# A change to a kernel

A Trainium2 kernel in raw Bass. Each change is traced through the code before it is run; then its result is given, and at the end why.

## The inputs

From the reference program:

~~~python
D_MODEL = 1024
BATCH = 1
SEQ = 128
DEPTH = 1
DEC_BATCH = 1
DEC_SEQ = 512
PAST_LEN = 128
GRID_W = 64
Q_BLOCK = 128
RMS_EPS = 1e-6
ROPE_THETA = 10000.0
N_MOD = 6
H_A = 8
KV_A = 2
HD_A = 128
H_B = 8
Q_LORA = 256
KV_LORA = 128
NOPE_B = 128
ROPE_B = 64
VD_B = 128
N_EXPERTS = 64
TOP_K = 8
N_GROUPS = 8
TOPK_GROUPS = 4
D_EXPERT = 256
D_SHARED = 256
ROUTED_SCALE = 2.5
EXPERT_BLOCK = 128
IN_SIZES = (H_A * HD_A, KV_A * HD_A, KV_A * HD_A, Q_LORA, KV_LORA, ROPE_B, D_MODEL, D_MODEL)
D_IN = H_A * HD_A + 2 * KV_A * HD_A + Q_LORA + KV_LORA + ROPE_B + 2 * D_MODEL
kernel_name = 'hybrid_gqa_mla_moe_diffusion_step'
~~~

The reference program's inputs, by name, type and shape:

~~~text
x_prompt: float32 [1, 128, 1024]
x_sample: float32 [1, 512, 1024]
c: float32 [1, 1024]
cache_gqa_k: float32 [1, 1, 2, 128, 128]
cache_gqa_v: float32 [1, 1, 2, 128, 128]
cache_mla_ckv: float32 [1, 1, 128, 128]
cache_mla_krope: float32 [1, 1, 128, 64]
c_ctx: float32 [1024]
w_mod: float32 [1, 1024, 6144]
b_mod: float32 [1, 6144]
norm1_g: float32 [1, 1024]
norm2_g: float32 [1, 1024]
w_in: float32 [1, 1024, 4032]
gqa_qn: float32 [1, 128]
gqa_kn: float32 [1, 128]
mla_qa_g: float32 [1, 256]
mla_kva_g: float32 [1, 128]
w_qb: float32 [1, 256, 1536]
w_kvb: float32 [1, 128, 2048]
mla_qn_nope: float32 [1, 128]
mla_qn_rope: float32 [1, 64]
mla_kn_nope: float32 [1, 128]
mla_kn_rope: float32 [1, 64]
w_oa: float32 [1, 1024, 1024]
w_ob: float32 [1, 1024, 1024]
w_out: float32 [1, 1024, 1024]
w_router: float32 [1, 1024, 64]
router_bias: float32 [1, 64]
w_e1: float32 [1, 64, 1024, 256]
w_e3: float32 [1, 64, 1024, 256]
w_e2: float32 [1, 64, 256, 1024]
w_s1: float32 [1, 1024, 256]
w_s3: float32 [1, 1024, 256]
w_s2: float32 [1, 256, 1024]
~~~

## The kernel

This version passes the check below. Parts that the changes do not touch are left out, as marked.

~~~python
from contextlib import ExitStack
import numpy as np
import concourse.bass as bass
from concourse import mybir
F32 = mybir.dt.float32
F32R = mybir.dt.float32r
I32 = mybir.dt.int32
ALU = mybir.AluOpType
ACT = mybir.ActivationFunctionType
AX_X = mybir.AxisListType.X
AX_XY = mybir.AxisListType.XY
P = 128
D = 1024
SEQ, LAT, PAST = 128, 512, 128
TOK = SEQ + LAT
NT = TOK // P
KT = D // P
# ... lines 18 to 21 left out
HA, KVA, HD = 8, 2, 128
# ... lines 23 to 25 left out
NE, TOPK, NG, TOPG = 64, 8, 8, 4
FE = 256
ROUTED_SCALE = 2.5
BIG = 1e30
OVF = TOK * TOPK // P
NBLK = NE + OVF
RING = 4
# ... lines 33 to 42 left out
    def at(self, off, *shape, rows=P):
        n = int(np.prod(shape))
        t, base = (self.tensors[0], 0) if off < self.border else (self.tensors[1], self.border)
        v = t[0:rows, off - base:off - base + n]
        if len(shape) == 2:
            v = v.rearrange("p (a b) -> p a b", a=shape[0])
        if len(shape) == 3:
            v = v.rearrange("p (a b c) -> p a b c", a=shape[0], b=shape[1])
        return v
# ... lines 52 to 55 left out
def build(nc, I, O, S, ctx):
    def sb(name, shape, dt=F32):
        return ctx.enter_context(nc.sbuf_tensor(name, shape, dt))
    def sem(name):
        return ctx.enter_context(nc.semaphore(name))
    M_H, M_OA, M_OB, M_R, M_SC, M_TB = 0, 5120, 10240, 15360, 31744, 40320
    M_END = M_TB + 9728
    mem_at = -(-nc.sbuf_base // 32) * 32
    mem = Mem(sb("mem_h", [P, M_OA]), sb("mem", [P, M_END - M_OA]), M_OA)
# ... lines 65 to 67 left out
    ident = sb("ident", [P, P])
    cols = sb("cols", [P, 84])
    modc = sb("modc", [P, 16, 2])
    small = sb("small", [P, 128])
    nhalf = sb("nhalf", [P, 16])
    psum = ctx.enter_context(nc.psum_tensor("psum", [P, 4096], F32))
    def bank(b, n=1):
        return psum[:, b * 512:(b + n) * 512]
# ... lines 76 to 115 left out
    rows = mem.at(M_SC + 5120, 128, rows=84)
# ... lines 117 to 127 left out
    class Chain:
        def __init__(self, eng, s, n=0):
            self.eng, self.s, self.n = eng, s, n
        def __call__(self, ins):
            self.n = self.n + 1
            ins.then_inc(self.s, 1)
            self.eng.wait_ge(self.s, self.n)
    with nc.Block() as block:
# ... lines 136 to 184 left out
        def _(act):
# ... lines 186 to 196 left out
            for t in range(NT):
                y = min(t, 1)
                act.wait_ge(s_xT, t + 1)
                for k in range(4, 8):
                    ins = act.activation(hT[:, k, t * P:(t + 1) * P],
# ... lines 202 to 205 left out
        def _(dve):
# ... lines 207 to 224 left out
            for t in range(NT):
                y = min(t, 1)
                dve.wait_ge(s_xT, t + 1)
                for k in range(4):
                    ins = dve.tensor_scalar(hT[:, k, t * P:(t + 1) * P],
# ... lines 230 to 332 left out
    with nc.Block() as block:
# ... lines 334 to 357 left out
        def _(pe):
# ... lines 359 to 376 left out
            def turn(i):
                pe.wait_ge(s_zn, i + 1)
                if i >= 2:
                    pe.wait_ge(s_ze, i - 1)
                    if remainder_of(i - 2):
                        pe.wait_ge(s_zl, remainder_of(i - 2))
                kind = CHUNKS[UNITS[i][0]][0]
                src = out_rows(i)
                for j in range({"q": 4, "kv": 2, "lat": 4}[kind]):
                    tr = pe.transpose(bank(4 + i % 2)[:, j * P:(j + 1) * P], src[:, j * P:(j + 1) * P], ident[:, :])
                tr.then_inc(s_zT, 1)
# ... lines 388 to 402 left out
        def _(act):
# ... lines 404 to 426 left out
            def untangle(i):
# ... lines 428 to 431 left out
                if kind == "q":
                    h = 4 * (c // 3)
                    ins = act.activation(qT[:, h:h + 4, t * P:(t + 1) * P], ps.rearrange("p (h t) -> p h t", h=4),
                                         ACT.Copy)
                elif kind == "kv":
                    ins = take_keys(ps, key_col(t))
                else:
# ... lines 439 to 441 left out
                    ins = take_latent(ps, key_col(t))
# ... lines 443 to 480 left out
        def _(dve):
# ... lines 482 to 486 left out
            def over(g, w):
# ... lines 488 to 493 left out
            def sums(i):
# ... lines 495 to 497 left out
                if kind == "lat":
                    for j, (a, w) in enumerate(((0, QL), (256, KVL), (384, ROPE))):
                        ins = dve.tensor_reduce(ss[:, j:j + 1], q[:, a:a + w], AX_X, ALU.add)
# ... lines 501 to 506 left out
            def apply(i):
# ... lines 508 to 532 left out
                for a, b in ((0, h), (h, 0)):
                    ins = dve.tensor_tensor(r3[:, :, a:a + h], n3[:, :, b:b + h],
# ... lines 535 to 537 left out
            def lows(ps, col, keys, rope):
                if keys:
                    ins = dve.tensor_tensor(kLoA[:, :, col:col + P], ps[:, 0:256].rearrange("p (g t) -> p g t", g=KVA),
                                            kHiA[:, :, col:col + P].bitcast(F32), ALU.subtract)
                if rope:
                    ins = dve.tensor_tensor(krLo[:, col:col + P], ps[:, 3 * P:4 * P],
# ... lines 544 to 599 left out
    def attend(kind, oT, q_of, k_of, v_of, at):
# ... lines 601 to 625 left out
        with nc.Block() as block:
# ... lines 627 to 814 left out
            else:
                @block.gpsimd
                def _(pool):
                    def split(h):
# ... lines 819 to 823 left out
                        pool.tensor_tensor(ql, qT[:, h, :], qh.bitcast(F32), ALU.subtract).then_inc(s["ql"], 1)
# ... lines 825 to 827 left out
                    def rotate(t):
                        def over(v, w):
# ... lines 830 to 841 left out
                        pool.tensor_tensor(rc, rn, over(CqB[:, t, :], ROPE), ALU.mult).then_inc(s["rx"], 1)
# ... lines 843 to 864 left out
            def _(dve):
# ... lines 866 to 876 left out
                def remainder(h):
# ... lines 878 to 880 left out
                    dve.scalar_tensor_tensor(out=two(ql), in0=pQ, scalar=qk_gain, in1=two(qh.bitcast(F32)),
                                             op0=ALU.mult, op1=ALU.subtract).then_inc(s["ql"], 1)
                def rope_remainder(h):
                    low = q_of(h)[2][ROPE:P, :]
                    dve.wait_ge(s["qe"], 2 * h)
                    dve.tensor_tensor(low, pZ[ROPE:P, 0:TOK], low.bitcast(F32), ALU.subtract).then_inc(s["ql"], 1)
                def row_sums(t):
                    dve.wait_ge(s["rq"], t + 1)
                    dve.tensor_reduce(rss, rsq, AX_X, ALU.add).then_inc(s["rd"], 1)
                    dve.wait_ge(s["rd"], t + 1)
                    dve.tensor_scalar(rss, rss, 1.0 / ROPE, EPS, ALU.mult, ALU.add).then_inc(s["rm"], 1)
                def maximum(n):
                    t = TILES[n][1]
                    dve.wait_ge(s["S"], n + 1)
# ... lines 895 to 964 left out
    with nc.Block() as block:
        @block.tensor
        def _(pe):
# ... lines 968 to 975 left out
            def turn(h):
                pe.wait_ge(sk["kn"], h + 1)
                if h:
                    pe.wait_ge(sk["e"], h)
                else:
                    pe.wait_ge(sk["q_ms"], 1)
                for kt in range(NK):
                    tr = pe.transpose(pKT[:, kt * P:(kt + 1) * P], kn[h % 2][:, kt * P:(kt + 1) * P], ident[:, :])
                tr.then_inc(sk["T"], 1)
# ... lines 985 to 1041 left out
        def _(dve):
# ... lines 1043 to 1048 left out
            def norm(h):
                dve.wait_ge(sk["rs"], h + 1)
                dve.wait_ge(sk["v"], h + 1)
                dve.tensor_tensor(kn[h % 2].rearrange("p (k d) -> p k d", k=NK), pKV[h % 2][:, :, 0:NOPE],
                                  krs[h % 2].unsqueeze(2).to_broadcast([P, NK, NOPE]), ALU.mult).then_inc(sk["kn"], 1)
# ... lines 1054 to 1059 left out
            dve.scalar_tensor_tensor(out=halved(qB[0][1]), in0=pQ0, scalar=qk_gain, in1=halved(qB[0][0].bitcast(F32)),
                                     op0=ALU.mult, op1=ALU.subtract).then_inc(sk["q_l"], 1)
# ... lines 1062 to 1086 left out
    HALF = TOK // 2
# ... lines 1088 to 1099 left out
    part = [mem.at(M_TB + 6784 + HALF * f, HALF) for f in range(2)]
# ... lines 1101 to 1104 left out
    with nc.Block() as block:
# ... lines 1106 to 1113 left out
        def _(sp):
            def load_mod(c, b):
                if not (isinstance(c, int) and c < 2):
                    sp.wait_ge(sg["ma"], c - 1)
                sp.dma_start(wmh[b], w_mod_v[:, :, bass.ds(c * MC + 2 * D, MC)]).then_inc(s_wmh[b], 16)
                sp.dma_start(brow[b][0:1, :], I["b_mod"][:, bass.ds(c * MC + 2 * D, MC)]).then_inc(s_wmh[b], 16)
            def load(phase, c, j, b):
# ... lines 1121 to 1126 left out
                for q, (w, o) in enumerate((((w_in_v, C_GA), (w_oa_v, 0)), ((w_in_v, C_GB), (w_ob_v, 0)))[phase]):
                    sp.dma_start(wraw[b][:, q], w[:, :, bass.ds(j * P + o, P)]).then_inc(s_mw[b], 16)
# ... lines 1129 to 1168 left out
        def _(act):
# ... lines 1170 to 1185 left out
            def store_mod(c, b):
                act.wait_ge(sg["mo"], c)
                act.dma_start(S["mod_rows"][:, bass.ds(c * MC - MC, MC)], mrow[1 - b]).then_inc(s_mrow[1 - b], 16)
            def do(phase, c, j, b, last=False):
# ... lines 1190 to 1200 left out
                for f in range(2):
                    ins = act.activation(sig[f], bank(4 * b + f)[:, 0:HALF], ACT.Sigmoid)
                ins.then_inc(sg["sig"], 1)
# ... lines 1204 to 1217 left out
        def _(pool):
            def weights_lo(phase, c, j, b):
                if isinstance(c, int) and c == 0:
                    return
                for q in range(2):
                    pool.wait_ge(sg["wh"], 2 * c + q - 1)
                    pool.tensor_tensor(wlo[b][:, q, :, :], wraw[b][:, q], whi[b][:, q, :, :].bitcast(F32),
                                       ALU.subtract).then_inc(sg["wl"], 1)
            over_chunks(pool, weights_lo)
        @block.vector
        def _(dve):
            def rows_lo(n, hi, lo, raw):
                for k in range(KT):
                    dve.wait_ge(sg["xh"], 8 * n + k + 1)
                    dve.tensor_tensor(lo[:, k, :], raw[:, k, :], hi[:, k, :].bitcast(F32), ALU.subtract).then_inc(sg["xl"], 1)
            def accumulate(c, b):
                dve.wait_ge(s_wmh[b], 16 * c + 32 - 16 * b)
                for k in range(KT):
                    for y in range(2):
                        if k:
                            dve.wait_ge(sg["mac"], 16 * c + 2 * k + y - 1)
                        ins = dve.scalar_tensor_tensor(out=macc[b][y], in0=wmh[b][:, k, :],
# ... lines 1240 to 1242 left out
                        ins.then_inc(sg["mac"], 1)
                dve.wait_ge(sg["mac"], 16 * c + 16)
                dve.sem_inc(sg["ma"], 1)
            def combine(phase, c, j, b):
# ... lines 1247 to 1253 left out
                for f in range(2):
# ... lines 1255 to 1258 left out
                    else:
                        dve.tensor_tensor(part[f], sig[f], y, ALU.mult).then_inc(sg["x"], 1)
                if phase == 1:
                    dve.wait_ge(sg["x"], 2 * c - 14)
                    for f in range(2):
                        m = mT[:, bass.ds(j, 1), f * HALF:(f + 1) * HALF].rearrange("p a t -> p (a t)")
                        dve.tensor_tensor(m, m, part[f], ALU.add).then_inc(sg["m"], 1)
# ... lines 1266 to 1271 left out
    h2T = hT
# ... lines 1273 to 1278 left out
    sc = mem.at(M_OB + 3584, NT, NE)
    RS1, RS2 = small[:, 0:1], small[:, 1:2]
    sel = mem.at(M_OB + 3904, NT, NE)
    wn = mem.at(M_OB + 4224, NT, NE)
    rsc = mem.at(M_OB + 4544, 576)
# ... lines 1284 to 1287 left out
    tri, ones = cst[:, 0:128], cst[:, 128:256]
    enum, gtri, pnum = cst[:, 256:320], cst[:, 320:384], cst[:, 384:385]
    triX, triI = cst[0:NE, 385:449], cst[0:NE, 449:513]
    recs = mem.at(M_SC + 8192, NT * TOPK, 4).bitcast(I32)
    kidx = mem.at(M_SC + 8352, NT * TOPK).bitcast(I32)
    tabs = mem.at(M_TB + 9288, NBLK + RING + 1, 4).bitcast(I32)
    SLOT = (1, 0, 3, 2)
    w13 = [mem.at(M_R + 6144 * SLOT[u], 2, KT, FE) for u in range(RING)]
    w2 = [mem.at(M_R + 6144 * SLOT[u] + 4096, 2, D) for u in range(RING)]
    gainb = mem.at(M_SC + 2048, D)
    SH = RING - 1
    s_cst = sem("s_cst")
    s_rec = sem("s_rec")
    s_tin = sem("s_tin")
    s_tz = sem("s_tz")
    s_shw = sem("s_shw")
    s_sel = sem("s_sel")
# ... lines 1305 to 1311 left out
    sr = {n: sem(f"s_r_{n}") for n in names}
    sh = {n: sem(f"s_sh_{n}") for n in ("h", "si", "g", "T", "te", "y", "ye")}
    def shared_up(pe, t, out):
        for k in range(KT):
            mm = pe.matmul(out.rearrange("p (a n) -> p a n", a=2), h2T[:, k, t * P:(t + 1) * P],
# ... lines 1317 to 1323 stand in the diff
        dve.wait_ge(sr["sc"], t + 1)
        chain(dve.tensor_tensor(bia, sc[:, t, :], rbias, ALU.add))
        for g in range(NG):
            ins = dve.max(gm8[:, g, :], bia[:, g * 8:g * 8 + 8])
        chain(ins)
        chain(dve.tensor_tensor(gs.unsqueeze(2), gm8[:, :, 0:1], gm8[:, :, 1:2], ALU.add))
        other = gs.unsqueeze(1).to_broadcast([P, NG, NG])
        own = gs.unsqueeze(2).to_broadcast([P, NG, NG])
        a, b = gA64.rearrange("p (a b) -> p a b", a=8), gB64.rearrange("p (a b) -> p a b", a=8)
        dve.tensor_tensor(a, other, own, ALU.is_gt)
        chain(dve.tensor_tensor(b, other, own, ALU.is_equal))
        chain(dve.tensor_tensor(b, b, gtri.rearrange("p (a b) -> p a b", a=8), ALU.mult))
        chain(dve.tensor_tensor(a, a, b, ALU.add))
        chain(dve.tensor_reduce(rank, a, AX_X, ALU.add))
        chain(dve.tensor_scalar(rank, rank, float(TOPG), None, ALU.is_lt))
# ... lines 1339 to 1341 left out
        chain(dve.tensor_tensor(mv, bv, rank.unsqueeze(2).to_broadcast([P, NG, 8]), ALU.mult))
        chain(dve.tensor_tensor(mv, mv, gs.unsqueeze(2).to_broadcast([P, NG, 8]), ALU.add))
        chain(dve.max(m8, msk))
        chain(dve.match_replace(rep, m8, msk, -2 * BIG))
        chain(dve.tensor_scalar(sel[:, t, :], rep, -1.5 * BIG, None, ALU.is_lt))
        dve.sem_inc(s_sel, 1)
        chain(dve.tensor_tensor(wn[:, t, :], sc[:, t, :], sel[:, t, :], ALU.mult))
        chain(dve.tensor_reduce(wsum, wn[:, t, :], AX_X, ALU.add))
        chain(dve.reciprocal(wsum, wsum))
        chain(dve.tensor_scalar(wn[:, t, :], wn[:, t, :], wsum, ROUTED_SCALE, ALU.mult, ALU.mult))
        select_chain[0] = chain.n
    with nc.Block() as block:
        @block.sync
        def _(sp):
# ... lines 1356 to 1358 left out
            for r, a in enumerate((2, 3, 6, 7, 4, 5, 0, 1)):
                row = S["mod_rows"][r % 2:r % 2 + 1, r // 2 * D:(r // 2 + 1) * D]
                sp.dma_start(modb[:, a, :], row.to_broadcast([P, D])).then_inc(s_modb, 16)
            sp.dma_start(gainb, I["norm2_g"].to_broadcast([P, D])).then_inc(s_modb, 16)
            sp.dma_start(xres[1], I["x_sample"][0, 0:P, :]).then_inc(s_xr[1], 16)
            sp.dma_start(wr, I["w_router"][0].rearrange("(k p) n -> p k n", p=P)).then_inc(s_wr, 16)
            sp.dma_start(rbias, I["router_bias"].to_broadcast([P, NE])).then_inc(s_rb, 16)
            sp.dma_start(cst[:, :], I["route_consts"]).then_inc(s_cst, 16)
            for a, n in enumerate(("w_s1", "w_s3")):
                sp.dma_start(w13[SH][:, a], I[n][0].rearrange("(k p) n -> p k n", p=P)).then_inc(s_shw, 16)
            sp.dma_start(w2[SH], I["w_s2"][0].rearrange("(f p) n -> p f n", p=P)).then_inc(s_shw, 16)
            sp.dma_start(recs[:, :, :], I["records"]).then_inc(s_rec, 16)
            sp.dma_start(tabs[:, 0:NBLK, :], I["empty_slots"]).then_inc(s_tz, 16)
            sp.wait_ge(s_tz, 16)
            sp.dma_start(S["slots"].rearrange("(p n) w -> p n w", n=NBLK), tabs[:, 0:NBLK, :]).then_inc(s_tin, 16)
            for t in range(NT):
                if t >= 1 and t + 1 < NT:
                    sp.wait_ge(sr["x"], 2 * t)
                    sp.dma_start(xres[(t + 1) % 2], I["x_sample"][0, t * P:(t + 1) * P, :])\
                      .then_inc(s_xr[(t + 1) % 2], 16)
                sp.wait_ge(sr["hp"], t + 1)
                sp.dma_start(S["h2"][t * P:(t + 1) * P, :], h2p).then_inc(s_hp, 16)
# ... lines 1381 to 1394 stand in the diff
                    pe.wait_ge(sr["teV"], t)
                    pe.wait_ge(sr["teA"], t)
                for k in range(KT):
                    tr = pe.transpose(bank(4, 2)[:, k * P:(k + 1) * P], h2[:, k * P:(k + 1) * P], ident[:, :])
                tr.then_inc(sr["T"], 1)
            def router(t):
# ... lines 1401 to 1405 left out
                    pe.wait_ge(sr["sc"], t)
                for k in range(KT):
                    mm = pe.matmul(bank(6)[:, t * NE:(t + 1) * NE], h2T[:, k, t * P:(t + 1) * P], wr[:, k, :],
                                   start=(k == 0), stop=(k == KT - 1))
# ... lines 1410 to 1420 stand in the diff
        def _(act):
            for t in range(NT):
                act.wait_ge(sr["x"], 2 * t + 2)
                if t >= 1:
# ... lines 1425 to 1431 left out
                act.activation(h2T[:, 4:8, t * P:(t + 1) * P], bank(5).rearrange("p (k t) -> p k t", k=4), ACT.Copy)\
# ... lines 1433 to 1435 left out
        @block.gpsimd
        def _(pool):
            for t in range(NT):
                pool.wait_ge(sr["sq"], t + 1)
# ... lines 1440 to 1450 stand in the diff
                dve.wait_ge(s_xr[t % 2], 16 * (t // 2 + 1))
                dve.tensor_tensor(x1[:, t, :], bank(2 * (t % 2), 2), modb[:, 2 + y, :], ALU.mult)\
# ... lines 1453 to 1458 stand in the diff
                                                 op0=ALU.add, op1=ALU.mult).then_inc(sr["c"], 1)
                    dve.wait_ge(sr["c"], 2)
                dve.wait_ge(sr["rs"], t + 1)
                if t >= 1:
                    dve.wait_ge(sr["T"], t)
                    dve.wait_ge(sr["hp"], t)
                dve.scalar_tensor_tensor(out=h2, in0=x1[:, t, :], scalar=RS2, in1=modb[:, 4 + y, :],
                                         op0=ALU.mult, op1=ALU.mult).then_inc(sr["h"], 1)
                dve.wait_ge(sr["h"], 2 * t + 1)
# ... lines 1468 to 1473 stand in the diff
            select(dve, NT - 2)
    g2b = modb[:, 0:2, :]
    ysh = mem.at(M_OA + 2048, NT, D)
    B0 = M_TB + 5120
# ... lines 1478 to 1509 stand in the diff
    w13_src = [I[n][0].rearrange("e (p k) n -> p e k n", k=KT) for n in ("w_e1", "w_e3")]
    w2_src = I["w_e2"][0].rearrange("e (p f) n -> p e f n", p=P)
    def load_w13(sp, n, u):
        for a in range(2):
            sp.dma_start(w13[u][:, a], w13_src[a][:, bass.ds(n, 1)].rearrange("p e k n -> p (e k) n"))\
              .then_inc(s_w13[u], 16)
    def load_w2(sp, n, u):
        sp.dma_start(w2[u], w2_src[:, bass.ds(n, 1)].rearrange("p e f n -> p (e f) n")).then_inc(s_w2[u], 16)
    xg = [mem.at(B0 + 768 + 1024 * b, D) for b in range(2)]
    yb = [mem.at(M_H + 4096, D), mem.at(B0 + 2816, D)]
    def halves(name, byte, *shape):
        return nc.alloc_sbuf_tensor_at(name, [P, *shape], F32R, offset=byte)
    wHi13 = [halves(f"e_whi13_{b}", mem_at + 4 * o, 2, KT, FE) for b, o in enumerate((M_H, M_OA + 2048))]
# ... lines 1523 to 1535 left out
    sums = [S["sums"], S["sums1"]]
    def wslot(tab, n, w):
        return tab[:, bass.ds(n, 1), w:w + 1].rearrange("p n w -> p (n w)")
    with nc.Block() as block:
        @block.sync
# ... lines 1541 to 1553 stand in the diff
            sp.wait_ge(sh["ye"], NT)
            sp.dma_start(S["sums"][(NT - 1) * P:NT * P, :], ysh[:, NT - 1, :]).then_inc(s_acc, 16)
        @block.tensor
        def _(pe):
            def turn(t):
                pe.wait_ge(sh["g"], t + 1)
# ... lines 1560 to 1565 stand in the diff
                    pe.wait_ge(sh["ye"], t)
                for c in range(2):
                    for f in range(2):
                        mm = pe.matmul(bank(2 + c), gT[:, f, :], w2[SH][:, f, c * 512:(c + 1) * 512],
# ... lines 1570 to 1600 stand in the diff
        @block.scalar
        def _(act):
            def silu(t):
                act.wait_ge(sh["h"], t + 1)
                act.activation(hs, up_bank(t)[:, 0:FE], ACT.Silu).then_inc(sh["si"], 1)
            silu(0)
            for t in range(NT):
                act.wait_ge(sh["T"], t + 1)
                act.activation(gT.rearrange("p f t -> p (f t)"), bank(1)[:, 0:256], ACT.Copy).then_inc(sh["te"], 1)
                if t + 1 < NT:
                    act.wait_ge(sh["g"], t + 1)
                    silu(t + 1)
                act.wait_ge(sh["y"], t + 1)
# ... lines 1614 to 1626 stand in the diff
            pool.wait_ge(s_acc0, 16 * NT)
            for n in range(2):
                pool.tensor_copy(gi[n][:, :], wslot(tabs, n, 0)).then_inc(se["gi"], 1)
                pool.wait_ge(se["gi"], n + 1)
                pool.indirect_dma_start(out=xg[n], out_offset=None, in_=S["h2"],
                                        in_offset=bass.IndirectOffsetOnAxis(ap=gi[n][:, 0:1], axis=0),
                                        bounds_check=TOK - 1, oob_is_err=False).then_inc(s_xg[n], 16)
        @block.vector
        def _(dve):
            def product(t):
                dve.wait_ge(sh["si"], t + 1)
# ... lines 1638 to 1695 stand in the diff
        LAST = NE // RING - 1
        def run(eng, step):
            for n in range(2 * RING):
                step(n, n // RING, n % RING, lambda k, n=n: None if n >= k else False)
            with eng.Fori(2, LAST) as i:
                for u in range(RING):
                    step(RING * i + u, i, u, lambda k: None)
            nb = eng.value_load(nblk[0:1, 0:1], min_val=NE, max_val=NBLK)
            for n in range(RING * LAST, NE):
                step(n, LAST, n % RING, lambda k, n=n: None if n - k < NE else n - k < nb)
            with eng.Fori(LAST + 1, NBLK // RING + 1) as i:
# ... lines 1707 to 1711 left out
        def due(eng, cond, what):
            if cond is None:
                what()
            elif cond is not False:
# ... lines 1716 to 1718 left out
        def _(sp):
# ... lines 1720 to 1723 left out
            def late(n, u):
                e = sp.value_load(ove[0:1, bass.ds(n - NE, 1)], min_val=0, max_val=NE - 1)
                sp.wait_ge(se["u"], n - RING + 1)
                load_w13(sp, e, u)
            step(SH, SH)
            load_w2(sp, SH, SH)
# ... lines 1730 to 1732 left out
            nb = sp.value_load(nblk[0:1, 0:1], min_val=NE, max_val=NBLK)
# ... lines 1734 to 1740 left out
        def _(pool):
# ... lines 1742 to 1745 left out
            def step(n, i, u, guard):
                first = isinstance(n, int)
                def gather():
# ... lines 1749 to 1755 left out
                    pool.indirect_dma_start(out=xg[b], out_offset=None, in_=S["h2"],
                                            in_offset=bass.IndirectOffsetOnAxis(ap=gi[b][:, 0:1], axis=0),
                                            bounds_check=TOK - 1, oob_is_err=False).then_inc(s_xg[b], 16)
                def scatter():
# ... lines 1760 to 1767 left out
                    pool.indirect_dma_start(out=sums[b], out_offset=bass.IndirectOffsetOnAxis(ap=si[b][:, 0:1], axis=0),
                                            in_=yb[b], in_offset=None, compute_op=ALU.add,
                                            bounds_check=TOK - 1, oob_is_err=False).then_inc(s_sc[b], 16)
# ... lines 1771 to 1776 left out
        def _(pe):
# ... lines 1778 to 1781 left out
            def step(n, i, u, guard):
# ... lines 1783 to 1787 left out
                def down():
                    v = (u - 2) % RING
                    pe.wait_ge(s_w2[v], 16 * (i + (u - 2) // RING + 1))
                    pe.wait_ge(se["te"], n - 1)
                    if not (isinstance(n, int) and n == 2):
                        pe.wait_ge(se["ye"], n - 2)
                    for c in range(2):
                        cs = slice(c * 512, (c + 1) * 512)
                        for f in range(2):
                            mm = pe.matmul(pY[:, cs], gT[:, f, :], w2[v][:, f, cs], start=(f == 0), stop=(f == 1))
                    mm.then_inc(se["y"], 1)
# ... lines 1799 to 1803 left out
                def up():
                    pe.wait_ge(se["xl"], 2 * n + 2)
                    pe.wait_ge(se["l13"], 2 * n + 2)
                    for k in range(KT):
                        mm = thrice(pH.rearrange("p (a n) -> p a n", a=2), xHi[:, k, :], xLo[:, k, :],
                                    wHi13[u % 2][:, :, k, :], wLo13[u][:, :, k, :], k == 0, k == KT - 1)
                    mm.then_inc(se["u"], 1)
# ... lines 1811 to 1816 left out
        def _(act):
            def hi_w13(n, i, u):
                act.wait_ge(s_w13[u], 32 * (i + 1))
                for a in range(2):
                    act.activation(wHi13[u % 2][:, a], w13[u][:, a], ACT.Copy).then_inc(se["h13"], 1)
# ... lines 1822 to 1864 left out
        def _(dve):
# ... lines 1866 to 1870 left out
            def step(n, i, u, guard):
                def take_x():
                    for h in range(2):
                        dve.wait_ge(se["xh"], 2 * n + h + 1)
                        dve.tensor_tensor(xLo[:, 4 * h:4 * h + 4, :].rearrange("p k t -> p (k t)"),
                                          pX[:, 512 * h:512 * (h + 1)],
                                          xHi[:, 4 * h:4 * h + 4, :].bitcast(F32).rearrange("p k t -> p (k t)"),
                                          ALU.subtract).then_inc(se["xl"], 1)
                def next_w13():
                    lo_w13(n + 1, (u + 1) % RING)
                def product():
                    dve.wait_ge(se["sl"], n + 1)
                    dve.tensor_tensor(gg.rearrange("p (f q) -> p q f", f=2), hs.rearrange("p (q f) -> p q f", f=2),
                                      pH[:, FE:2 * FE].rearrange("p (q f) -> p q f", f=2), ALU.mult)\
                       .then_inc(se["g"], 1)
# ... lines 1886 to 1919 left out
def rope_tables(width):
    t = np.arange(LAT)
    axis = width // 2
# ... lines 1923 to 1958 left out
def kernel(**inputs):
# ... lines 1960 to 1962 left out
    arrays, ins = {}, {}
    for name, a in [(n, inputs[n]) for n in _INS] + list(constants().items()):
        a = np.ascontiguousarray(a)
        arrays[f"in_{name}"] = a
        ins[name] = nc.dram_tensor(f"in_{name}", a.shape, mybir.dt.from_np(a.dtype), kind="ExternalInput").ap()
    outs = {n: nc.dram_tensor(f"out_{n}", s, F32, kind="ExternalOutput").ap() for n, s in _OUTS}
    scratch = {
        "mod_rows": nc.dram_tensor("mod_rows", [2, 4 * D], F32, kind="Internal").ap(),
        "h2": nc.dram_tensor("h2", [TOK, D], F32, kind="Internal").ap(),
        "slots": nc.dram_tensor("slots", [P * NBLK, 4], I32, kind="Internal").ap(),
        "sums": nc.dram_tensor("sums", [TOK, D], F32, kind="Internal").ap(),
        "sums1": nc.dram_tensor("sums1", [TOK, D], F32, kind="Internal").ap(),
# ... lines 1975 to 1978 left out
~~~

## The check

Each version is built for the chip and then run in the instruction-level simulator with its race detector on. The run must end, and the outputs must be finite and agree with the reference within bounds. A version can fail by a data race, a semaphore race, a deadlock, NaN or inf, wrong values, a read of memory that it has not written, or a refusal by the build. The simulator fills memory that was never written with NaN and refuses most reads of bytes that still belong to an earlier tile.

## Change 1, to the kernel above

~~~diff
--- before.py
+++ after.py
@@ -1317,7 +1317,96 @@
                            w13[SH][:, :, k, :], start=(k == 0), stop=(k == KT - 1))
         return mm
     def up_bank(t):
-        return bank(7 if t == 0 else 0)
+        return bank(2 if t == 0 else 0)
+    RT = M_SC + 7168
+    qv, isn, blkv, gsel = (mem.at(RT + NE * n, NE) for n in range(4))
+    eqb = mem.at(RT + 256, TOPK * NE)
+    diag = mem.at(RT + 256, 3, NE, rows=NE)
+    k8 = mem.at(RT + 768, NT, TOPK)
+    w8 = mem.at(RT + 808, NT, TOPK)
+    owner = mem.at(RT + 848, NE, rows=NE)
+    over = [small[0:NE, 4 + t:5 + t] for t in range(NT + 1)]
+    cur, flag, rank1, step1, mine = (small[0:NE, 10 + n:11 + n] for n in range(5))
+    pPos, pCnt, pRank = bank(7)[:, 0:NE], bank(7)[0:NE, NE:NE + 1], bank(7)[0:NE, NE + 2:NE + 3]
+    pBc = bank(7)[:, 128:128 + 3 * NE].rearrange("p (a e) -> p a e", a=3)
+    pOwn, pNb = bank(7)[0:1, 320:320 + NE], bank(7)[0:1, 384:385]
+    s_rv, s_pos, s_bcol, s_rank, s_diag, s_bc, s_own, s_er, s_k8, s_tsc = (
+        sem(n) for n in ("s_rv", "s_pos", "s_bcol", "s_rank", "s_diag", "s_bc", "s_own", "s_er", "s_k8", "s_tsc"))
+    route_chain = [0]
+    def place(pe, t):
+        pe.wait_ge(s_sel, t + 1)
+        if t:
+            pe.wait_ge(s_k8, 2 * t)
+        for a in range(t + 1):
+            mm = pe.matmul(pPos, tri if a == t else ones, sel[:, a, :], start=(a == 0), stop=(a == t))
+        if t:
+            for a in range(t + 1):
+                mm = pe.matmul(pCnt, sel[:, a, :], ones[:, 0:1], start=(a == 0), stop=(a == t))
+        mm.then_inc(s_pos, 1)
+    def ranks(pe, t):
+        pe.wait_ge(s_bcol, t)
+        pe.matmul(pRank, triX, flag, start=True, stop=False)
+        pe.matmul(pRank, ones[0:NE, 0:NE], over[t], start=False, stop=True).then_inc(s_rank, 1)
+    def spread(pe, t):
+        pe.wait_ge(s_diag, t)
+        pe.matmul(bank(7)[:, 128:128 + 3 * NE], ones[0:NE, :], diag.rearrange("p a e -> p (a e)"),
+                  start=True, stop=True).then_inc(s_bc, 1)
+    def blocks_of(dve, t):
+        chain = Chain(dve, s_rv, route_chain[0])
+        dve.wait_ge(s_pos, t + 1)
+        chain(dve.tensor_scalar(over[t + 1], pCnt, float(P), None, ALU.is_gt))
+        for a in range(2, t + 1):
+            chain(dve.scalar_tensor_tensor(out=over[t + 1], in0=pCnt, scalar=float(P * a), in1=over[t + 1],
+                                           op0=ALU.is_gt, op1=ALU.add))
+        dve.tensor_tensor(flag, over[t + 1], over[t], ALU.subtract).then_inc(s_bcol, 1)
+        route_chain[0] = chain.n
+    def new_blocks(dve, t):
+        chain = Chain(dve, s_rv, route_chain[0])
+        dve.wait_ge(s_rank, t)
+        dve.wait_ge(s_bcol, t)
+        chain(dve.tensor_scalar(rank1, pRank, 1.0, None, ALU.add))
+        chain(dve.scalar_tensor_tensor(out=step1, in0=rank1, scalar=float(NE - 1), in1=cur,
+                                       op0=ALU.add, op1=ALU.subtract))
+        for n, v in enumerate((over[t], cur, step1)):
+            ins = dve.tensor_scalar(diag[:, n, :], ident[0:NE, 0:NE], v, None, ALU.mult)
+        ins.then_inc(s_diag, 1)
+        chain(dve.tensor_scalar(mine, rank1, flag, -1.0, ALU.mult, ALU.add))
+        chain(dve.scalar_tensor_tensor(out=owner, in0=enum[0:NE, :], scalar=mine, in1=owner,
+                                       op0=ALU.is_equal, op1=ALU.add))
+        chain(dve.scalar_tensor_tensor(out=cur, in0=step1, scalar=flag, in1=cur, op0=ALU.mult, op1=ALU.add))
+        route_chain[0] = chain.n
+    def slots_of(dve, t):
+        chain = Chain(dve, s_rv, route_chain[0])
+        dve.wait_ge(s_pos, t + 1)
+        if t == 0:
+            dve.wait_ge(s_rec, 16)
+            chain(dve.scalar_tensor_tensor(out=gsel, in0=pPos, scalar=float(NBLK), in1=enum, op0=ALU.mult, op1=ALU.add))
+        else:
+            dve.wait_ge(s_bc, t)
+            chain(dve.tensor_copy(qv, pPos))
+            chain(dve.scalar_tensor_tensor(out=qv, in0=pBc[:, 0, :], scalar=-float(P), in1=qv, op0=ALU.mult, op1=ALU.add))
+            chain(dve.tensor_scalar(isn, qv, float(P), None, ALU.is_ge))
+            chain(dve.tensor_tensor(blkv, isn, pBc[:, 2, :], ALU.mult))
+            chain(dve.tensor_tensor(blkv, blkv, pBc[:, 1, :], ALU.add))
+            chain(dve.scalar_tensor_tensor(out=qv, in0=isn, scalar=-float(P), in1=qv, op0=ALU.mult, op1=ALU.add))
+            chain(dve.scalar_tensor_tensor(out=gsel, in0=qv, scalar=float(NBLK), in1=blkv, op0=ALU.mult, op1=ALU.add))
+        chain(dve.scalar_tensor_tensor(out=gsel, in0=gsel, scalar=1.0, in1=sel[:, t, :], op0=ALU.add, op1=ALU.mult))
+        chain(dve.max(k8[:, t, :], gsel))
+        e3 = eqb.rearrange("p (k e) -> p k e", k=TOPK)
+        chain(dve.tensor_tensor(e3, gsel.unsqueeze(1).to_broadcast([P, TOPK, NE]),
+                                k8[:, t, :].unsqueeze(2).to_broadcast([P, TOPK, NE]), ALU.is_equal))
+        chain(dve.tensor_tensor(e3, e3, wn[:, t, :].unsqueeze(1).to_broadcast([P, TOPK, NE]), ALU.mult))
+        chain(dve.tensor_reduce(w8[:, t, :], e3, AX_X, ALU.add))
+        dve.tensor_scalar(kidx[:, t * TOPK:(t + 1) * TOPK], k8[:, t, :], -1.0, None, ALU.add).then_inc(s_k8, 1)
+        dve.tensor_copy(recs[:, t * TOPK:(t + 1) * TOPK, 2:3].bitcast(F32), w8[:, t, :].unsqueeze(2)).then_inc(s_k8, 1)
+        route_chain[0] = chain.n
+    def scatter_slots(pool, t, part):
+        pool.wait_ge(s_tin, 16)
+        pool.wait_ge(s_k8, 2 * (t + 1))
+        for n in range(t * TOPK + part[0], t * TOPK + part[1]):
+            pool.indirect_dma_start(out=S["slots"], out_offset=bass.IndirectOffsetOnAxis(ap=kidx[:, n:n + 1], axis=0),
+                                    in_=recs[:, n, :], in_offset=None,
+                                    bounds_check=P * NBLK - 1, oob_is_err=False).then_inc(s_tsc, 16)
     select_chain = [0]
     def select(dve, t):
         chain = Chain(dve, s_rsel, select_chain[0])
@@ -1381,14 +1470,15 @@
         @block.tensor
         def _(pe):
             pe.wait_ge(s_wout, 16 * KT)
-            def out_proj(t):
-                if t >= 2:
+            def out_proj(t, half=None):
+                if t >= 2 and half != 1:
                     pe.wait_ge(sr["x"], 2 * (t - 2) + 2)
-                for c in range(2):
+                for c in range(2) if half is None else (half,):
                     for k in range(KT):
                         mm = pe.matmul(bank(2 * (t % 2) + c), mT[:, k, t * P:(t + 1) * P],
                                        wout[k][:, c * 512:(c + 1) * 512], start=(k == 0), stop=(k == KT - 1))
-                mm.then_inc(sr["a"], 1)
+                if half != 0:
+                    mm.then_inc(sr["a"], 1)
             def turn(t):
                 pe.wait_ge(sr["h"], 2 * (t + 1))
                 if t >= 1:
@@ -1410,11 +1500,19 @@
                 mm.then_inc(sr["lg"], 1)
             out_proj(0)
             for t in range(1, NT):
-                out_proj(t)
+                out_proj(t, 0)
+                if t >= 2:
+                    place(pe, t - 2)
+                out_proj(t, 1)
+                if t >= 3:
+                    ranks(pe, t - 2)
                 turn(t - 1)
                 router(t - 1)
+                if t >= 3:
+                    spread(pe, t - 2)
             pe.wait_ge(s_shw, 48)
-            shared_up(pe, 0, bank(7)).then_inc(sh["h"], 1)
+            pe.wait_ge(sr["x"], 2 * NT - 2)
+            shared_up(pe, 0, up_bank(0)).then_inc(sh["h"], 1)
             turn(NT - 1)
             router(NT - 1)
         @block.scalar
@@ -1440,11 +1538,23 @@
                 pool.tensor_scalar(RS1, RS1, 1.0 / D, EPS, ALU.mult, ALU.add).then_inc(sr["ms"], 1)
                 pool.wait_ge(sr["ms"], t + 1)
                 pool.tensor_tensor(RS2, RS1, nhalf[:, 0:1], ALU.pow).then_inc(sr["rs"], 1)
+                if t == 2:
+                    scatter_slots(pool, 0, (0, 4))
+                if t == 3:
+                    scatter_slots(pool, 0, (4, 8))
+                    scatter_slots(pool, 1, (0, 4))
+                if t == 4:
+                    scatter_slots(pool, 1, (4, 8))
         @block.vector
         def _(dve):
             dve.wait_ge(s_modb, 16 * 9)
             dve.wait_ge(s_rb, 16)
             dve.wait_ge(s_cst, 16)
+            chain = Chain(dve, s_rv, route_chain[0])
+            dve.memset(over[1], 0.0)
+            dve.memset(owner, 0.0)
+            chain(dve.tensor_copy(cur, pnum[0:NE, :]))
+            route_chain[0] = chain.n
             for t in range(NT):
                 y = min(t, 1)
                 dve.wait_ge(sr["a"], t + 1)
@@ -1453,6 +1563,8 @@
                    .then_inc(sr["x"], 1)
                 dve.wait_ge(sr["x"], 2 * t + 1)
                 dve.tensor_tensor(x1[:, t, :], x1[:, t, :], xres[t % 2], ALU.add).then_inc(sr["x"], 1)
+                if t >= 3:
+                    new_blocks(dve, t - 2)
                 if t == 0:
                     for a in (4, 5):
                         dve.scalar_tensor_tensor(out=modb[:, a, :], in0=modb[:, a, :], scalar=1.0, in1=gainb,
@@ -1468,6 +1580,10 @@
                 dve.tensor_tensor(h2, h2, modb[:, 6 + y, :], ALU.add).then_inc(sr["h"], 1)
                 if 1 <= t < NT - 1:
                     select(dve, t - 1)
+                if t >= 2:
+                    slots_of(dve, t - 2)
+                if 2 <= t < NT - 1:
+                    blocks_of(dve, t - 1)
                 dve.wait_ge(sr["T"], t + 1)
                 dve.tensor_copy(h2T[:, 0:4, t * P:(t + 1) * P], bank(4).rearrange("p (k t) -> p k t", k=4))\
                    .then_inc(sr["teV"], 1)
@@ -1478,32 +1594,9 @@
     hs = mem.at(B0, FE)
     gg = mem.at(B0 + 256, FE)
     gT = mem.at(B0 + 512, 2, P)
-    rt = mem.at(B0 + 768, 3392)
-    def rv(n, *shape):
-        off = n * 320
-        v = rt[:, off:off + int(np.prod(shape))]
-        return v.rearrange("p (a b) -> p a b", a=shape[0]) if len(shape) == 2 else v
-    posv, jv, gsel = (rv(n, NT, NE) for n in range(3))
-    ostart, oend = rt[:, 2880:2944], rt[:, 2944:3008]
-    k8 = rt[:, 3136:3176].rearrange("p (t k) -> p t k", k=8)
-    w8 = rt[:, 3176:3216].rearrange("p (t k) -> p t k", k=8)
-    oblk, oblkb = rt[0:NE, 3216:3217], rt[0:NE, 3220:3348]
-    ecol = rt[:, 3349:3350]
-    cnt = rt[0:NE, 3350:3351]
-    eqb = mem.at(M_OB + 2048, TOPK * NE)
     ove = sb("ove", [1, P], I32)
     nblk = sb("nblk", [1, 1], I32)
-    s_rv = sem("s_rv")
     s_acc = sem("s_acc")
-    s_pos = sem("s_pos")
-    s_cnt = sem("s_cnt")
-    s_ob = sem("s_ob")
-    s_os = sem("s_os")
-    s_ec = sem("s_ec")
-    s_er = sem("s_er")
-    s_ove = sem("s_ove")
-    s_k8 = sem("s_k8")
-    s_tsc = sem("s_tsc")
     s_tab = sem("s_tab")
     s_w13 = [sem(f"s_w13_{u}") for u in range(RING)]
     s_w2 = [sem(f"s_w2_{u}") for u in range(RING)]
@@ -1541,13 +1634,17 @@
         def _(sp):
             for u in range(SH):
                 load_w13(sp, u, u)
-                load_w2(sp, u, u)
+                if u < SH - 1:
+                    load_w2(sp, u, u)
             sp.wait_ge(s_zero, 1)
             for t in range(NT):
                 sp.dma_start(S["sums1"][t * P:(t + 1) * P, :], xg[1]).then_inc(s_acc0, 16)
             for t in range(NT - 1):
                 sp.wait_ge(sh["ye"], t + 1)
                 sp.dma_start(S["sums"][t * P:(t + 1) * P, :], ysh[:, t, :]).then_inc(s_acc, 16)
+            sp.wait_ge(s_k8, 2 * NT)
+            sp.wait_ge(s_er, 1)
+            load_w2(sp, SH - 1, SH - 1)
             sp.wait_ge(s_tsc, 16 * NT * TOPK)
             sp.dma_start(tabs[:, 0:NBLK, :], S["slots"].rearrange("(r a n) w -> a r n w", a=16, n=NBLK))\
               .then_inc(s_tab, 16)
@@ -1560,6 +1657,12 @@
                 for f in range(2):
                     tr = pe.transpose(bank(1)[:, f * P:(f + 1) * P], gg[:, f * P:(f + 1) * P], ident[:, :])
                 tr.then_inc(sh["T"], 1)
+            def up(t, k0, k1):
+                for k in range(k0, k1):
+                    mm = pe.matmul(up_bank(t).rearrange("p (a n) -> p a n", a=2), h2T[:, k, t * P:(t + 1) * P],
+                                   w13[SH][:, :, k, :], start=(k == 0), stop=(k == KT - 1))
+                if k1 == KT:
+                    mm.then_inc(sh["h"], 1)
             def down(t):
                 pe.wait_ge(sh["te"], t + 1)
                 if t >= 1:
@@ -1570,31 +1673,32 @@
                                        start=(f == 0), stop=(f == 1))
                 mm.then_inc(sh["y"], 1)
             pe.wait_ge(s_cst, 16)
-            def count(t):
-                return pe.matmul(bank(5)[0:NE, 0:1], sel[:, t, :], ones[:, 0:1], start=(t == 0), stop=(t == NT - 1))
-            def place(t, a):
-                return pe.matmul(bank(4)[:, t * NE:(t + 1) * NE], tri if a == t else ones, sel[:, a, :],
-                                 start=(a == 0), stop=(a == t))
-            pe.wait_ge(s_sel, NT - 1)
-            for t in range(NT):
-                for a in range(min(t + 1, NT - 1)):
-                    place(t, a)
-            for t in range(NT - 1):
-                count(t)
-            pe.wait_ge(s_sel, NT)
-            count(NT - 1).then_inc(s_cnt, 1)
-            mm = place(NT - 1, NT - 1)
-            mm.then_inc(s_pos, 1)
-            pe.wait_ge(s_ob, 1)
-            pe.matmul(bank(6)[:, 0:NE], oblkb, triX, start=True, stop=True)
-            pe.matmul(bank(6)[:, NE:2 * NE], oblkb, triI, start=True, stop=True).then_inc(s_os, 1)
+            place(pe, 3)
             turn(0)
-            for t in range(1, NT):
+            pe.wait_ge(sh["g"], 1)
+            up(1, 0, 2)
+            ranks(pe, 3)
+            up(1, 2, 4)
+            spread(pe, 3)
+            up(1, 4, KT)
+            down(0)
+            turn(1)
+            pe.wait_ge(sh["g"], 2)
+            place(pe, 4)
+            up(2, 0, 2)
+            ranks(pe, 4)
+            up(2, 2, 4)
+            spread(pe, 4)
+            up(2, 4, KT)
+            pe.wait_ge(s_own, 1)
+            pe.wait_ge(s_k8, 2 * NT)
+            pe.matmul(pOwn, pnum[0:NE, :], owner, start=True, stop=True)
+            pe.matmul(pNb, over[NT], ones[0:NE, 0:1], start=True, stop=True).then_inc(s_er, 1)
+            down(1)
+            turn(2)
+            for t in range(3, NT):
                 pe.wait_ge(sh["g"], t)
-                shared_up(pe, t, up_bank(t)).then_inc(sh["h"], 1)
-                if t == 2:
-                    pe.wait_ge(s_ec, 1)
-                    pe.matmul(bank(7)[0:1, 0:P], ecol, ident[:, :], start=True, stop=True).then_inc(s_er, 1)
+                up(t, 0, KT)
                 down(t - 1)
                 turn(t)
             down(NT - 1)
@@ -1614,13 +1718,8 @@
                 act.activation(ysh[:, t, :], bank(2, 2), ACT.Copy).then_inc(sh["ye"], 1)
         @block.gpsimd
         def _(pool):
-            pool.wait_ge(s_tin, 16)
-            for n in range(NT * TOPK):
-                if n % TOPK == 0:
-                    pool.wait_ge(s_k8, 2 * (n // TOPK + 1))
-                pool.indirect_dma_start(out=S["slots"], out_offset=bass.IndirectOffsetOnAxis(ap=kidx[:, n:n + 1], axis=0),
-                                        in_=recs[:, n, :], in_offset=None,
-                                        bounds_check=P * NBLK - 1, oob_is_err=False).then_inc(s_tsc, 16)
+            for t in range(2, NT):
+                scatter_slots(pool, t, (0, TOPK))
             pool.wait_ge(s_tab, 16)
             pool.wait_ge(s_hp, 16 * NT)
             pool.wait_ge(se["z"], 1)
@@ -1638,58 +1737,23 @@
                 if t >= 1:
                     dve.wait_ge(sh["T"], t)
                 dve.tensor_tensor(gg, hs, up_bank(t)[:, FE:2 * FE], ALU.mult).then_inc(sh["g"], 1)
-            chain = Chain(dve, s_rv)
             dve.memset(xg[1], 0.0).then_inc(s_zero, 1)
+            product(0)
+            blocks_of(dve, 3)
             dve.wait_ge(s_hp, 16 * NT)
             select(dve, NT - 1)
-            product(0)
-            dve.wait_ge(s_cnt, 1)
-            chain(dve.tensor_copy(cnt, bank(5)[0:NE, 0:1]))
-            chain(dve.tensor_scalar(oblk, cnt, float(P), None, ALU.is_gt))
-            for a in range(2, NT):
-                chain(dve.scalar_tensor_tensor(out=oblk, in0=cnt, scalar=float(P * a), in1=oblk,
-                                               op0=ALU.is_gt, op1=ALU.add))
-            dve.tensor_scalar(oblkb, ones[0:NE, :], oblk, None, ALU.mult).then_inc(s_ob, 1)
-            dve.wait_ge(s_pos, 1)
-            chain(dve.tensor_copy(posv, bank(4)[:, 0:NT * NE].rearrange("p (t e) -> p t e", t=NT)))
-            chain(dve.tensor_scalar(jv, posv, float(P), None, ALU.is_ge))
-            for a in range(2, NT):
-                chain(dve.scalar_tensor_tensor(out=jv, in0=posv, scalar=float(P * a), in1=jv,
-                                               op0=ALU.is_ge, op1=ALU.add))
-            chain(dve.scalar_tensor_tensor(out=posv, in0=jv, scalar=-float(P), in1=posv, op0=ALU.mult, op1=ALU.add))
-            dve.wait_ge(s_os, 1)
-            chain(dve.tensor_copy(rt[:, 2880:3008], bank(6)[:, 0:2 * NE]))
-            chain(dve.tensor_tensor(ostart, ostart, enum, ALU.subtract))
-            chain(dve.tensor_scalar(ostart, ostart, float(NE - 1), None, ALU.add))
-            chain(dve.tensor_tensor(gsel, jv, ostart.unsqueeze(1).to_broadcast([P, NT, NE]), ALU.add))
-            chain(dve.tensor_scalar(jv, jv, 1.0, None, ALU.is_ge))
-            chain(dve.tensor_tensor(gsel, gsel, jv, ALU.mult))
-            chain(dve.tensor_tensor(gsel, gsel, enum.unsqueeze(1).to_broadcast([P, NT, NE]), ALU.add))
-            chain(dve.scalar_tensor_tensor(out=gsel, in0=posv, scalar=float(NBLK), in1=gsel,
-                                           op0=ALU.mult, op1=ALU.add))
-            chain(dve.scalar_tensor_tensor(out=gsel, in0=gsel, scalar=1.0, in1=sel, op0=ALU.add, op1=ALU.mult))
-            dve.wait_ge(s_rec, 16)
-            for t in range(NT):
-                chain(dve.max(k8[:, t, :], gsel[:, t, :]))
-                e3 = eqb.rearrange("p (k e) -> p k e", k=TOPK)
-                chain(dve.tensor_tensor(e3, gsel[:, t, :].unsqueeze(1).to_broadcast([P, TOPK, NE]),
-                                        k8[:, t, :].unsqueeze(2).to_broadcast([P, TOPK, NE]), ALU.is_equal))
-                chain(dve.tensor_tensor(e3, e3, wn[:, t, :].unsqueeze(1).to_broadcast([P, TOPK, NE]), ALU.mult))
-                chain(dve.tensor_reduce(w8[:, t, :], e3, AX_X, ALU.add))
-                dve.tensor_scalar(kidx[:, t * TOPK:(t + 1) * TOPK], k8[:, t, :], -1.0, None, ALU.add)\
-                   .then_inc(s_k8, 1)
-                dve.tensor_copy(recs[:, t * TOPK:(t + 1) * TOPK, 2:3].bitcast(F32), w8[:, t, :].unsqueeze(2))\
-                   .then_inc(s_k8, 1)
-                if t == 0:
-                    product(1)
-                    chain(dve.tensor_scalar(eqb[:, 0:NE], oend, pnum, None, ALU.is_le))
-                    chain(dve.tensor_reduce(ecol, eqb[:, 0:NE], AX_X, ALU.add))
-                    dve.tensor_scalar(ecol, ecol, float(NE - 1), None, ALU.min).then_inc(s_ec, 1)
-                    chain(dve.tensor_scalar(nblk[:, :], oend[0:1, NE - 1:NE], float(NE), None, ALU.add))
-            dve.wait_ge(s_k8, 2 * NT)
+            new_blocks(dve, 3)
+            slots_of(dve, 3)
+            product(1)
+            blocks_of(dve, 4)
+            new_blocks(dve, 4)
+            dve.sem_inc(s_own, 1)
+            slots_of(dve, 4)
             dve.memset(xg[0], 0.0).then_inc(se["z"], 1)
+            chain = Chain(dve, s_rv, route_chain[0])
             dve.wait_ge(s_er, 1)
-            chain(dve.tensor_copy(ove[:, :], bank(7)[0:1, 0:P]))
+            chain(dve.tensor_copy(ove[:, 0:NE], pOwn))
+            chain(dve.tensor_scalar(nblk[:, :], pNb, float(NE), None, ALU.add))
             for t in range(2, NT):
                 product(t)
     with nc.Block() as block:
~~~

### Trace

1. Hunks in order.
 - Helpers: `up_bank(0)` moves from bank 7 to bank 2. New scratch at `RT = M_SC + 7168`, columns 4 to 14 of `small`, all bank-7 views, ten semaphores, and `place`, `ranks`, `spread`, `blocks_of`, `new_blocks`, `slots_of`, `scatter_slots`.
 - Router block PE: `out_proj` is halved, routing matmuls are interleaved, and a wait on `sr["x"]` precedes `shared_up`.
 - Pool: scatters at t = 2, 3, 4. DVE: initial memsets plus routing calls.
 - Between blocks: `rt`, the old `eqb` and ten semaphores go.
 - Shared block: `w2[2]` loads late, PE and DVE run tiles 3 and 4 of routing, Pool scatters tiles 2 to 4, and `ove`/`nblk` come from `pOwn`/`pNb`.

2. Scratch extents. Relative to RT: four 64-wide vectors 0..256, `eqb` 256..768, `diag` 256..448 inside it, `k8` 768..808, `w8` 808..848, `owner` 848..912. The end is M_SC+8080, below `recs` at M_SC+8192. Bank 7 columns: pPos 0..64, pCnt 64, pRank 66, pBc 128..320, pOwn 320..384, pNb 384. All fit in 512. Other users of M_SC+7168 and of `small` in the router block are in left-out lines, so that part stays open.

3. Does a weight load hit RT? `SLOT[2]` is 3, so `w2[2]` starts at 15360+18432+4096 = 37888, which is M_SC+6144, and ends at M_SC+8192. It covers RT. `w13[2]` is M_SC+2048..6144 and `w2[3]` is M_SC..2048, both clear. The load now follows `sp.wait_ge(s_k8, 2 * NT)` and `sp.wait_ge(s_er, 1)`. The tenth `s_k8` increment is on the copy that reads `w8(4)`, the last DVE use; `s_er` comes after the PE read of `owner`. The `diag` read ended before `s_bc` 4. Those two waits suffice.

4. Router block, PE against DVE.
 - PE t=2: `place(0)` needs s_sel 1 (`select(0)`, DVE t=1) and gives s_pos 1.
 - DVE t=2: `select(1)` gives s_sel 2, `slots_of(0)` gives s_k8 2, and `blocks_of(1)` waits s_pos 2.
 - PE t=3: `out_proj(3,0)` needs x 4, done at DVE t=1. `place(1)` needs s_sel 2 and s_k8 2 and gives s_pos 2. `ranks(1)` needs s_bcol 1. Then come turn(2), router(2), and `spread(1)` on s_diag 1.
 - DVE t=3: `new_blocks(1)` on s_rank 1, `select(2)`, `slots_of(1)` on s_bc 1, `blocks_of(2)` on s_pos 3.
 - PE t=4: `place(2)` needs s_sel 3 and s_k8 4, `ranks(2)` s_bcol 2, turn(3), router(3), `spread(2)` s_diag 2. DVE t=4: `new_blocks(2)`, `slots_of(2)`, s_k8 6.
 No cycle shows. One dependency is new: turn(2) now depends on `select(1)`, hence on ACT's `sc` 2. Where ACT forms `sc` relative to its T wait is left out; an `if t >= 1` branch stands before the h2T evacuation.

5. Pool. `scatter_slots(pool, 0, (0, 4))` follows the `rs` increment of t=2, so DVE reaches `slots_of(0)`. At t=3 the wait for s_k8 4 follows rs 4, which DVE t=3 needs. Increments total 40 × 16 = 640, matching `16 * NT * TOPK`. `slots_of(0)` waits for `s_rec`, and the scatter waits for `s_tin`.

6. Bank 7 conflicts. PSUM must be guarded by bank and quadrant, as the Trainium skill's "PSUM — Partial Sum Buffer" says, so each PE write needs the previous DVE read finished.
 - `place(t)` waits s_k8 2t, after every pPos and pBc read of tile t-1.
 - `ranks(t)` waits s_bcol t, after the chained pCnt reads.
 - `spread(t)` waits s_diag t, after the chained pRank read; what follows (`mine`, `owner`, `cur`) reads SBUF only.
 - `pOwn` waits s_k8 10.
 DVE never overlaps a PE write there.

7. Accumulation groups. A start clears the whole bank's bits on the quadrants it touches. In bank 7 pPos closes before pCnt starts, and the two pRank matmuls are adjacent. `up(1, 0, 2)`, `ranks`, `up(1, 2, 4)` interleave bank 0 with bank 7, so the open bank-0 group keeps its bits. `out_proj(t,0)` is a complete group in its own bank.

8. Bank 2 for shared tile 0. Odd tiles use banks 2 and 3; the last is t=3, whose read gives x 7. `pe.wait_ge(sr["x"], 2 * NT - 2)` is 8, which covers it. out_proj(4) uses 0 and 1. `down(0)` overwrites bank 2 only after te 1, hence T 1, hence g 1, after both readers.

9. Shared block. `place(3)`: s_sel 4, s_k8 6, gives s_pos 4. DVE: product(0) gives g 1, `blocks_of(3)` s_bcol 3, `select(4)` s_sel 5, `new_blocks(3)` s_rank 3 and s_diag 3, `slots_of(3)` s_bc 3 and s_k8 8. PE: up(1) finishes h 2, down(0), turn(1). product(1) needs si 2, from silu(1) on h 2, and gives g 2. PE then runs `place(4)` (s_sel 5, s_k8 8, s_pos 5), `ranks(4)`, `spread(4)`, h 3. `s_own` comes before `slots_of(4)`, which needs s_bc 4, already issued, so s_k8 10 arrives and then s_er. DVE's `wait_ge(s_er, 1)` passes, product(2) gives g 3, and turn(2) follows. The loop t=3, 4 waits g 3 and g 4 before reusing bank 0. It terminates.

10. Removed order: product(0) now precedes `wait_ge(s_hp, 16 * NT)`. Could `gg` or `gT` overwrite `h2p` under its DMA? The place of `h2p` is left out. ACT already wrote `hs` at B0 and DVE already wrote `xg[1]` at B0+1792 without that wait. The old wait plausibly served `rt`, which is gone. Unproven, but no printed line shows an overlap with B0+256..768.

11. Values. Cumulative counts grow by at most 128 per tile, so `flag` is 0 or 1. A count of exactly 128 leaves over = 0; the next position 128 gives isn = 1 and flag = 1, consistent. `step1` = rank+1+63-cur, so cur+step1 = NE+rank. `diag` carries over[t] and the old `cur`; `cur` updates afterwards. `mine` is rank or -1, matching at most one `enum`. pOwn sums expert ids; nblk = NE + sum of over[5]. `over[1]`, `owner` and `cur` are initialised before use.

12. `ove` is written only in 0:64. Overflow reads use n - NE, at most the forties, so they stay inside.

13. Operand legality and chaining. Each DVE instruction has one PSUM tensor input at most. Matmul shapes agree: triX [64,64] with flag [64,1], pnum [64,1] with owner [64,64]. Same-engine dependent reads are chained; `flag` is covered by the s_bcol wait. `diag` against `eqb`: slots_of(t) waits s_bc t, and earlier eqb reads are chained. Semaphores: ten added, ten removed.

14. Weighing. The riskiest access is the RT scratch under `w2[2]`, closed by the two waits before the late load. Left over are the hidden tenants of M_SC+7168 and `small`, ACT's order, and the place of `h2p`. No printed line leads to a failure, so the forecast is a pass.

Verdict before the run: it passes the check (chance of passing: 77 in 100).

### Result

The version passed the check. It also gave the right result on a Trainium2 chip.

## Why change 1 passed

A near version deadlocked:

~~~text
DeadlockException: Deadlock detected!
simulate(): machine quiescent with 20 timeline(s) still parked — deadlock:
  Core 0: PE waits for DVE, DVE waits for PE.
  The program has branches, so an instruction said to be still to come may never run.
  Core 0: PE is stuck at I-7594 (Matmult, kernel.py:1348): s_bcol (Sem203) is 0 and must be >= 1. DVE I-7992 (TensorTensor, kernel.py:1361) would add 1, but comes 2 instructions afte
~~~

From that version to this one:

~~~diff
--- before.py
+++ after.py
@@ -1552,5 +1552,5 @@
             dve.wait_ge(s_cst, 16)
             chain = Chain(dve, s_rv, route_chain[0])
-            dve.memset(over[0], 0.0)
+            dve.memset(over[1], 0.0)
             dve.memset(owner, 0.0)
             chain(dve.tensor_copy(cur, pnum[0:NE, :]))
@@ -1558,6 +1558,4 @@
             for t in range(NT):
                 y = min(t, 1)
-                if t >= 3:
-                    blocks_of(dve, t - 2)
                 dve.wait_ge(sr["a"], t + 1)
                 dve.wait_ge(s_xr[t % 2], 16 * (t // 2 + 1))
@@ -1585,4 +1583,6 @@
                 if t >= 2:
                     slots_of(dve, t - 2)
+                if 2 <= t < NT - 1:
+                    blocks_of(dve, t - 1)
                 dve.wait_ge(sr["T"], t + 1)
                 dve.tensor_copy(h2T[:, 0:4, t * P:(t + 1) * P], bank(4).rearrange("p (k t) -> p k t", k=4))\
~~~

The weak point is PE's new `ranks(pe, t - 2)`, placed ahead of `turn(t - 1)`. In PE iteration 3, `ranks(1)` waits for `s_bcol` 1, and only afterwards can `turn(2)` raise `sr["T"]` to 3. DVE iteration 2 ends on `dve.wait_ge(sr["T"], t + 1)`, which is T 3. So `blocks_of(1)`, which raises `s_bcol`, must be issued before that wait.

The passing version does this with `if 2 <= t < NT - 1: blocks_of(dve, t - 1)` above the T wait. Its own input, `s_pos` 2, comes from `place(1)`. That needs `s_sel` 2 and `s_k8` 2, both raised earlier in DVE iteration 2, and the preceding `out_proj(3, 0)` needs only `sr["x"]` 4. The same order repeats for `blocks_of(2)` in iteration 3.

The near version called `blocks_of(dve, t - 2)` at the top of iteration 3, behind T 3. PE then holds at `ranks(1)` while DVE holds at T 3. The message shows this: PE is stuck on a Matmult with `s_bcol` at 0, and the DVE TensorTensor that would add 1 is still to come. That is the `flag` subtraction in `blocks_of`, the only printed instruction that raises `s_bcol`. The message is cut off before DVE's own wait; T 3 follows from the code. The rule is in-order issue per engine plus the printed waits. The changed memset is a separate repair that plays no part in this deadlock: `blocks_of(1)` subtracts `over[1]`, which the near version never set to 0.

The trace in hindsight. Step 4 decided it: it puts `blocks_of(1)` in DVE t=2 and `turn(2)` after `ranks(1)`. It says "No cycle shows" without setting `dve.wait_ge(sr["T"], t + 1)` against `blocks_of`, the exact order that the near version broke, so the central risk was closed only in part.

One sentence of step 4 is false: "One dependency is new" undercounts. `place(0)` now stands ahead of `turn(1)`, so `turn(1)` depends on `select(0)` and `sc` 1, and `turn(3)` likewise depends on `select(2)`. Recounted and correct: scratch end M_SC+8080, `w2[2]` from 37888 to M_SC+8192, 640 scatter increments, x 7 against a wait for 8, ten semaphores each way.

Steps 2, 4 and 10 leaned on left-out lines (tenants of the scratch and of `small`, ACT's order, the place of `h2p`). The simulator pass shows no fault there that its checks see; the chip's right result is a separate run and shows no wrong value there.

To carry over. When a matmul with a cross-engine wait is put ahead of existing PE work, check that the other engine raises that semaphore before its own wait on the work that now comes later, iteration by iteration.
